# A change to a kernel

A Trainium2 kernel in raw Bass. Each change is traced through the code before it is run; then its result is given, and at the end why.

## The inputs

From the reference program:

~~~python
D_MODEL = 1024
BATCH = 1
SEQ = 512
DEPTH = 2
N_A_LAYERS = DEPTH // 2
N_B_LAYERS = DEPTH - N_A_LAYERS
HEAD_DIM = 64
SB_HEADS = D_MODEL // HEAD_DIM
NSA_HEADS = D_MODEL // HEAD_DIM
NSA_KV_GROUPS = 4
NSA_HPG = NSA_HEADS // NSA_KV_GROUPS
CMP_LEN = 32
CMP_STRIDE = 16
CMP_HIDDEN = 256
SEL_LEN = 64
SEL_TOPK = 16
WINDOW = 512
D_FF = 4 * D_MODEL
ROPE_THETA = 500000.0
ROT_DIM = HEAD_DIM // 4
Q_BLOCK = 128
NORM_EPS = 1e-5
NEG = -1e30
FORCED_SCORE = 1e6
DEPTH_2 = 1
N_META = 16
GRID_W = 64
EPS = 1e-6
A_HEADS = 8
A_HEAD_DIM = 64
A_QK_WIDTH = A_HEADS * 2 * A_HEAD_DIM
A_V_WIDTH = A_HEADS * 2 * A_HEAD_DIM
B_HEADS = 8
B_KV_HEADS = 2
B_GROUP = B_HEADS // B_KV_HEADS
B_HEAD_DIM = 128
B_Q_WIDTH = B_HEADS * B_HEAD_DIM
B_KV_WIDTH = B_KV_HEADS * B_HEAD_DIM
ROPE_THETA_2 = 10000.0
SPLITS = (A_QK_WIDTH, A_QK_WIDTH, A_V_WIDTH, B_Q_WIDTH, B_KV_WIDTH, B_KV_WIDTH, D_MODEL, D_MODEL)
IN_WIDTH = sum(SPLITS)
N_EXPERTS = 16
EXPERT_FF = 512
CAPACITY_FACTOR = 2
def setup_inputs(seed=0):
    out = dict(first_inputs(seed))
    for name, value in second_inputs(seed + 1).items():
        if name != "x":
            out[name + "_2"] = value
    return out
def setup_inputs(seed=0):
    import zlib
    import numpy as np
    out = dict(_drawn_inputs(seed))
    spreads = {}
    factors = {'kv_norm': 8.0,
     'nsa_gate_b': 3.86,
     'g_mix_2': 3.503,
     'lambda_q1_2': 8.0,
     'lambda_k1_2': 3.312,
     'lambda_q2_2': 2.902,
     'g_subln_2': 5.089,
     'g_qnorm_2': 8.0,
     'g_knorm_2': 8.0,
     'g_ffn_2': 3.475}
    for name, (base, spread) in spreads.items():
        noise = np.random.default_rng([zlib.crc32(name.encode()), seed]).standard_normal(out[name].shape)
        drawn = base * np.exp(spread * noise) if base else spread * noise
        out[name] = __import__('jax').numpy.asarray(drawn.astype(out[name].dtype))
    for name, factor in factors.items():
        out[name] = (out[name] * factor).astype(out[name].dtype)
    return out
~~~

## The kernel

This version passes the check below. Parts that the changes do not touch are left out, as marked.

~~~python
from contextlib import ExitStack, contextmanager
# ... lines 2 to 8 stand in the diff
KT = D // P
SEQ = 512
QT = SEQ // P
META = 16
L2 = SEQ + META
T2 = QT + 1
CH2 = L2 // 2
# ... lines 16 to 22 stand in the diff
CAUSAL_AT = [sum(CAUSAL_COLS[:i]) for i in range(QT)]
CAUSAL = sum(CAUSAL_COLS)
GROUPS = 4
# ... lines 26 to 32 left out
PROB_AT = [0, P, 3 * P, 6 * P]
# ... lines 34 to 40 left out
O_TAIL = 128
EXPERTS, CAP, EXPERT_FF = 16, 2 * L2 // 16, 512
# ... lines 43 to 46 left out
class Tally:
    def __init__(self, sem):
        self.sem, self.n, self.turn, self.per, self.start = sem, 0, None, 0, 0
    def inc(self, ins):
        ins.then_inc(self.sem, 1)
        self.n += 1
# ... lines 53 to 55 left out
def loop(eng, count, **per):
    tallies = per.pop("tallies", [])
    with eng.Fori(0, count) as turn:
        for t, k in tallies:
            t.turn, t.per, t.start = turn, k, t.n
        yield turn
        for t, k in tallies:
            assert t.n - t.start == k, (t.n - t.start, k)
            t.n, t.turn = t.start + k * count, None
class Ring:
# ... lines 66 to 68 left out
    def load(self, sp, name, sources, turns=1):
# ... lines 70 to 73 left out
        for j, s in enumerate(sources):
            slot = (self.at + j) % RING
            waits.append((slot, self.loads[slot], per[slot] + 1))
            per[slot] += s is not None
        self.plan[name] = [(slot, base, k, per[slot]) for slot, base, k in waits]
        def turn_loads(turn):
            for j, s in enumerate(sources):
                if s is None:
                    continue
                slot = (self.at + j) % RING
                sp.wait_ge(self.free, self.at + turn * n + j + 1)
                dst, src = s(self.tile[:, slot, :], turn)
                sp.dma_start(dst, src).then_inc(self.loaded[slot], 16)
# ... lines 87 to 92 left out
        for slot in range(RING):
            self.loads[slot] += per[slot] * turns
    def wait(self, pe, name, j, turn=0):
        slot, base, k, per = self.plan[name][j]
        pe.wait_ge(self.loaded[slot], (turn * per + base + k) * 16)
        return self.tile[:, slot, :]
def cols_tile(w, n_tile):
    def source(slot, turn):
        return (slot.rearrange("p (k n) -> p k n", n=P),
                w[:, bass.ds(n_tile(turn) * P, P)].rearrange("(k p) n -> p k n", p=P))
    return source
def rows_tiles(w, row_tile, col, width=512):
    k = D // width
    def source(slot, turn):
        return (slot.rearrange("p (k n) -> p k n", n=width),
                w[bass.ds(row_tile(turn) * P, k * P), bass.ds(col(turn), width)].rearrange("(k p) n -> p k n", p=P))
    return source
def build_program(nc, A, C, out):
    ctx = ExitStack()
    with ctx:
        def sb(name, shape, dt=F32, stack=ctx):
            return stack.enter_context(nc.sbuf_tensor(name, shape, dt))
        def sem(name):
            return ctx.enter_context(nc.semaphore(name))
        h = sb("h", [P, T2, D])
        xT = sb("xT", [P, KT, L2])
        ring_tile = sb("ring_tile", [P, RING, D])
# ... lines 120 to 122 left out
        gains = sb("gains", [P, 7, KT])
        ssq = sb("ssq", [P, T2])
# ... lines 125 to 130 stand in the diff
        st = ExitStack()
        qT = sb("qT", [P, 2, SEQ], stack=st)
# ... lines 133 to 139 left out
        past01 = sb("past01", [P, P], stack=st)
        past_neg = sb("past_neg", [P, P], stack=st)
# ... lines 142 to 149 stand in the diff
        blocks = sb("blocks", [P, 2, CMP_KT, GROUPS * N_CMP], stack=st)
        pos_rows = sb("pos_rows", [2 * CMP_KT, P], stack=st)
# ... lines 152 to 184 left out
        st = ExitStack()
# ... lines 186 to 214 left out
        st = ExitStack()
# ... lines 216 to 233 left out
        pick_no = sb("pick_no", [CAP, EXPERTS], U32, stack=st)
        no_get = sb("no_get", [CAP, 2, 1], U32, stack=st)
        no_put = sb("no_put", [CAP, 2, 1], U32, stack=st)
        aff_now = sb("aff_now", [CAP, 2, 1], stack=st)
        xs = sb("xs", [CAP, 2, D], stack=st)
# ... lines 239 to 241 left out
        hid_T = sb("hid_T", [P, 2, FT, CAP], stack=st)
        ys = sb("ys", [CAP, 2, D], stack=st)
# ... lines 244 to 249 stand in the diff
        h_upd = sem("h_upd")
        dve_step, act_step = sem("dve_step"), sem("act_step")
        norm_sq, norm_ms, norm_sd, norm_xn, norm_tp, norm_ev = (sem(f"norm_{s}") for s in ("sq", "ms", "sd", "xn", "tp", "ev"))
# ... lines 253 to 259 stand in the diff
        cmp_blk, cmp_mm, cmp_uu, cmp_ee, cmp_hh, cmp_kv, cmp_out = (
            sem(f"cmp_{s}") for s in ("blk", "mm", "uu", "ee", "hh", "kv", "out"))
        gate_mm, gate_x, gate_in = (sem(f"gate_{s}") for s in ("mm", "x", "in"))
        ns_grp, ns_q, ns_qe, ns_s, ns_m, ns_p, ns_f, ns_tt, ns_t, ns_o, ns_oe = (
            sem(f"ns_{s}") for s in ("grp", "q", "qe", "s", "m", "p", "f", "tt", "t", "o", "oe"))
        b2_in, b2_T, b2_ready = sem("b2_in"), sem("b2_T"), sem("b2_ready")
        lam_d, lam_e = sem("lam_d"), sem("lam_e")
        df_pj, df_pe, df_s, df_m, df_p, df_f, df_tt, df_t, df_o, df_sq, df_ms, df_v, df_sd, df_oe = (
            sem(f"df_{s}") for s in ("pj", "pe", "s", "m", "p", "f", "tt", "t", "o", "sq", "ms", "v", "sd", "oe"))
        br_mm, br_sig, br_m = (sem(f"br_{s}") for s in ("mm", "sig", "m"))
        gq_b, gq_br, gq_x, gq_sd, gq_s, gq_m, gq_p, gq_f, gq_tt, gq_t, gq_o, gq_oe = (
            sem(f"gq_{s}") for s in ("b", "br", "x", "sd", "s", "m", "p", "f", "tt", "t", "o", "oe"))
        moe_in, u_row, h_out, y_in = (sem(s) for s in ("moe_in", "u_row", "h_out", "y_in"))
        ex_done = sem("ex_done")
        u_out = [sem(f"u_out{k}") for k in range(2)]
        ex_x = [sem(f"ex_x{k}") for k in range(2)]
        rt_l, rt_x, rt_e, rt_a, rt_at, rt_s, rt_st, rt_oh, rt_pk, rt_in = (
            sem(f"rt_{s}") for s in ("l", "x", "e", "a", "at", "s", "st", "oh", "pk", "in"))
        ex_no, ex_xt, ex_xe, ex_gu, ex_sg, ex_h, ex_ht, ex_he, ex_y, ex_ye, ex_out = (
            sem(f"ex_{s}") for s in ("no", "xt", "xe", "gu", "sg", "h", "ht", "he", "y", "ye", "out"))
        ring = Ring(ring_tile, loaded, slot_free)
        NSA_CONST = 16 * 10
        B2_CONST, MOE_CONST = 16 * 12, 16 * 3
        NORM_TILES = [QT] * 6 + [T2] * 2 + [QT]
# ... lines 284 to 299 stand in the diff
            sp.wait_ge(out_sem, 16)
        ALL_CONST = 16 * (QT + 4 + 7)
        @block.sync
        def _(sp):
# ... lines 304 to 306 left out
            for dst, src in ((ident, C["ident"]), (tri_neg, C["tri_neg"]), (past01, C["past01"]), (past_neg, C["past_neg"])):
                sp.dma_start(dst[:, :], src[:, :]).then_inc(const_in, 16)
# ... lines 309 to 312 left out
            def pair(p):
                return [cols_tile(wq, lambda t: p(t)), cols_tile(wq, lambda t: KT + p(t)),
# ... lines 315 to 321 left out
            sp.wait_ge(h_upd, H_BEFORE[2])
            for dst, src in ((pos_rows[:, :], A["cmp_pos"].rearrange("c (k l) d -> (c k) (l d)", l=2)),
                             (cmp_w2[:, :, :, :], A["cmp_w2"].rearrange("c (e p) d -> p c e d", p=P)),
                             (gate_w[:, :, :], A["nsa_w_q"][0][:, D:D + N_GATES].rearrange("(k p) n -> p k n", p=P)),
# ... lines 326 to 328 left out
                sp.dma_start(dst, src).then_inc(nsa_in, 16)
            sp.dma_start(gain_bc[:, :], A["final_norm"].partition_broadcast(P)).then_inc(gain_in, 16)
            ring.load(sp, "kv", [cols_tile(A["nsa_w_kv"], lambda t, j=j: j) for j in range(12)])
            ring.load(sp, "cmp", [rows_tiles(A["cmp_w1"][c], lambda t, k=k: 4 * k, lambda t: 0, CMP_HID)
                                  for c in range(2) for k in range(CMP_KT // 4)])
            wq = A["nsa_w_q"][0]
            ring.load(sp, "nsa", [cols_tile(wq, lambda t: t * 2), None, None, None,
                                  cols_tile(wq, lambda t: t * 2 + 1), None, None, None], GROUPS)
            ring.load(sp, "nsa_o", [rows_tiles(A["nsa_w_o"][0], lambda t, k=k: 2 * k, lambda t, n=n: 512 * n)
# ... lines 338 to 344 stand in the diff
                             (lam_in[:, 0, :], A["lambda_q1_2"][0].partition_broadcast(P)),
                             (lam_in[:, 1, :], A["lambda_k1_2"][0].partition_broadcast(P)),
                             (lam_in[:, 2, :], A["lambda_q2_2"][0].partition_broadcast(P)),
                             (lam_in[:, 3, :], A["lambda_k2_2"][0].partition_broadcast(P))):
                sp.dma_start(dst, src).then_inc(b2_in, 16)
            w = A["w_in_2"][0]
            def head(p):
                return [cols_tile(w, lambda t, c=c: c + p(t)) for c in (W_IN["qa"], W_IN["ka"], W_IN["va"])] + [None]
            def branch(name, gate, out_w):
                pairs = [(cols_tile(w, lambda t, n=n: gate + t * 4 + n), cols_tile(out_w, lambda t, n=n: t * 4 + n)) for n in range(4)]
                ring.load(sp, name, [s for p in pairs for s in p], 2)
            ring.load(sp, "df_first", head(lambda t: 0))
            ring.load(sp, "df_loop", head(lambda t: t * 2 + 1) + head(lambda t: t * 2 + 2), HEADS2 // 2 - 1)
            ring.load(sp, "df_last", head(lambda t: HEADS2 - 1))
# ... lines 359 to 364 left out
            sp.wait_ge(h_upd, H_FFN)
            for dst, src in ((router_w[:, :, :], A["w_router_2"][0].rearrange("(k p) n -> p k n", p=P)),
                             (slot_no[:, :], C["slot_no"]), (token_no[:, :], C["token_no"])):
                sp.dma_start(dst, src).then_inc(moe_in, 16)
# ... lines 369 to 382 left out
        def norm_base(u):
            return sum(n for v, n in enumerate(NORM_TILES[:u]) if v not in PLAIN)
        def norm_act(act, u, eps_rows=None):
# ... lines 386 to 389 left out
            act.sem_inc(norm_sq, 1)
# ... lines 391 to 394 left out
        def norm_dve(dve, u, eps):
            base = norm_base(u)
            dve.wait_ge(norm_sq, u + 1)
            dve.tensor_scalar(rstd[:, :], ssq[:, :], 1.0 / D, eps, ALU.mult, ALU.add).then_inc(norm_ms, 1)
            dve.wait_ge(norm_sd, u + 1)
            step(dve, dve.reciprocal(rstd[:, :], rstd[:, :]))
            def scale(t):
                r = P if t < QT else META
                if t >= 2:
                    dve.wait_ge(norm_tp, 2 * (base + t - 1))
                dve.tensor_scalar(xn[0:r, t % 2, :], h[0:r, t, :], rstd[0:r, t:t + 1], None, ALU.mult).then_inc(norm_xn, 1)
            scale(0)
            for t in range(NORM_TILES[u]):
# ... lines 408 to 410 left out
                for c in range(2):
                    dve.wait_ge(norm_tp, 2 * (base + t) + c + 1)
# ... lines 413 to 418 stand in the diff
                r = P if t < QT else META
                pe.wait_ge(norm_xn, base + t + 1)
                if t >= 2:
                    pe.wait_ge(norm_ev, 2 * (base + t - 1))
                for c in range(2):
# ... lines 424 to 426 left out
                    last.then_inc(norm_tp, 1)
            pe.wait_ge(norm_ev, 2 * (base + NORM_TILES[u]))
        def plain_norm_dve(dve, u, eps, tiles):
            dve.wait_ge(norm_sq, u + 1)
            dve.tensor_scalar(rstd[:, :], ssq[:, :], 1.0 / D, eps, ALU.mult, ALU.add).then_inc(norm_ms, 1)
            dve.wait_ge(norm_sd, u + 1)
            step(dve, dve.reciprocal(rstd[:, :], rstd[:, :]))
            for t in range(tiles):
                dve.scalar_tensor_tensor(h[:, t, :], h[:, t, :], rstd[:, t:t + 1], gain_bc[:, :], ALU.mult, ALU.mult).then_inc(h_upd, 1)
        KV_ROT = {4: 0, 5: 1, 8: 2, 9: 3}
        def kv_pe(pe):
            pe.wait_ge(nsa_in, NSA_CONST)
            pe.transpose(bank[7][:, 0:2 * CMP_KT], pos_rows[:, :], ident[0:2 * CMP_KT, 0:2 * CMP_KT]).then_inc(pos_T, 1)
            def tile(n):
                slot = ring.wait(pe, "kv", n)
# ... lines 442 to 450 left out
                pe.sem_inc(slot_free, 1)
# ... lines 452 to 465 left out
            for c in range(2):
                for k in range(CMP_KT):
                    w = ring.wait(pe, "cmp", c * 4 + k // 4).rearrange("p (k n) -> p k n", n=CMP_HID)
# ... lines 469 to 473 left out
                    if k == CMP_KT - 1:
                        last.then_inc(cmp_mm, 1)
                        pe.wait_ge(cmp_mm, c + 1)
                        pe.sem_inc(slot_free, 1)
                    elif k % 4 == 3:
                        last.then_inc(slot_free, 1)
# ... lines 480 to 489 left out
        def kv_dve(dve):
# ... lines 491 to 510 left out
            for br, n0 in ((0, 4), (1, 8)):
                for n in (n0, n0 + 1):
                    dve.wait_ge(kv_mm, n + 1)
                    raw = (rope_a if n % 2 == 0 else rope_b)
                    dve.tensor_copy(raw[:, :], bank[n % 4][:, :]).then_inc(kv_ev, 1)
                for n in (n0, n0 + 1):
                    raw = (rope_a if n % 2 == 0 else rope_b)
# ... lines 518 to 556 left out
        def gates_dve(dve):
            dve.wait_ge(gate_mm, 1)
            dve.tensor_tensor(gates[:, :, :], bank[4][:, 0:QT * N_GATES].rearrange("p (t n) -> p t n", t=QT),
                              gate_b[:, :].unsqueeze(1).broadcast_to([P, QT, N_GATES]), ALU.add).then_inc(gate_x, 1)
# ... lines 561 to 583 left out
        def nsa_pe(pe, g):
            def project(u):
                slot = ring.wait(pe, "nsa", 4 * u, g)
                mm_T(pe, bank[7 - u][:, :], slot, xT[:, :, 0:SEQ]).then_inc(ns_q, 1)
                pe.wait_ge(ns_q, g * 4 + u + 1)
                pe.sem_inc(slot_free, 4)
# ... lines 590 to 592 left out
            def scores(n):
# ... lines 594 to 598 left out
                for k, tiles in enumerate(pieces(br)):
                    pe.wait_ge(ns_p, g * PER_GROUP + piece_before(n, k) + 4)
                    for i in tiles:
                        q, dst = slice(i * P, (i + 1) * P), score_bank(i, br)
# ... lines 603 to 649 left out
        def nsa_act(act, g):
# ... lines 651 to 661 left out
            def take(n):
                _, _, br = unit(n)
                act.wait_ge(ns_tt, g * UNITS + n + 1)
                if br == 0:
                    act.activation(probs_T[0:N_CMP, n % 2, 0:SEQ], bank[3][0:N_CMP, :], ACT.Copy).then_inc(ns_t, 1)
# ... lines 667 to 669 left out
                act.activation(probs_T[:, n % 2, 2 * SEQ:CAUSAL], bank[5][:, 0:256], ACT.Copy).then_inc(ns_t, 1)
# ... lines 671 to 675 left out
        def nsa_dve(dve, g):
            def one(ap):
# ... lines 678 to 682 left out
            dve.tensor_copy(vc_grp[:, :], one(v_cmp[:, bass.ds(g, 1), :])).then_inc(ns_grp, 1)
# ... lines 684 to 694 left out
            def maxima(n):
                br, p = n % BRANCHES, cmp_probs(n)
                for k, tiles in enumerate(pieces(br)):
                    dve.wait_ge(ns_s, g * PER_GROUP + piece(n, k) + 1)
                    if br == 0:
# ... lines 700 to 702 left out
                        dve.tensor_tensor(p, p, top[:, n % 2, :].unsqueeze(2).broadcast_to([P, QT, N_CMP]), ALU.subtract).then_inc(ns_m, 1)
# ... lines 704 to 708 left out
            for n in range(UNITS):
# ... lines 710 to 723 left out
                else:
                    for i in range(QT):
                        rows = probs[:, n % 2, PROB_AT[i]:PROB_AT[i] + P * (i + 1)]
# ... lines 727 to 739 left out
        def half(c):
            return slice(c * CH2, (c + 1) * CH2)
        def project2(pe, name, j, turn, made, taken, no):
            slot = ring.wait(pe, name, j, turn)
# ... lines 744 to 750 left out
        def project_v2(pe, name, j, turn, made, taken, no, slots):
            slot = ring.wait(pe, name, j, turn)
# ... lines 753 to 776 left out
        def weigh2(pe, n, t, u):
            r = rows_of(t)
            dst = bank[6][:, t * P:(t + 1) * P] if t < QT else bank[5][:, O_TAIL:O_TAIL + META]
# ... lines 780 to 787 left out
        def df_pe_head(pe, hd, u, parts):
            parts = iter(parts)
            def scores(t):
# ... lines 791 to 795 left out
                for m in range(2):
                    f = slice(HD * m, HD * m + HD)
                    for c in range(2):
                        dst, k = bank[2 * m + c][0:r, 0:CH2], slice(c * CH2, (c + 1) * CH2)
# ... lines 800 to 906 left out
        def branch_pe(pe, b):
            with loop(pe, 2) as turn:
                for n in range(4):
                    i = turn * 4 + (b * KT + n)
                    for m, src in enumerate((xT, oT)):
                        slot = ring.wait(pe, f"br{b}", 2 * n + m, turn)
# ... lines 913 to 1028 left out
        def gq_dve_turn(dve, kv):
# ... lines 1030 to 1049 left out
            def rotated(tile, c):
# ... lines 1051 to 1053 left out
                dve.wait_ge(dve_step, dve_t.value())
                dst = k2[:, 0, half(c)] if tile == 0 else q2[:, (tile - 1) % 2, half(c)]
# ... lines 1056 to 1070 left out
            def maxima(n):
                r, c = rows_of(n % T2), n % 2
                dve.wait_ge(gq_s, kv * UN + n + 1)
# ... lines 1074 to 1076 left out
            for n in range(UN):
# ... lines 1078 to 1083 left out
                dve.wait_ge(gq_p, kv * UN + n + 3)
# ... lines 1085 to 1096 left out
        def gq_out(dve, kv, j):
            dve.wait_ge(gq_o, kv * Q_PER_KV + j + 1)
# ... lines 1099 to 1101 left out
        def route_pe(pe):
# ... lines 1103 to 1110 left out
            for t in range(T2):
                r = rows_of(t)
                dst = bank[1][0:EXPERTS, t * P:(t + 1) * P] if t < QT else bank[2][0:EXPERTS, 0:META]
# ... lines 1114 to 1131 left out
        def route_dve(dve):
# ... lines 1133 to 1143 left out
            dve.tensor_tensor(logits[:, :, :], logits[:, :, :], wide(lmax[:, :]), ALU.subtract).then_inc(rt_x, 1)
# ... lines 1145 to 1173 left out
            for e in range(EXPERTS):
                if e >= 2:
                    dve.wait_ge(rt_pk, e - 1)
                dve.tensor_tensor(one_hot[:, e % 2, :, :], slot_no[:, :].unsqueeze(1).broadcast_to([P, T2, CAP]),
                                  slot_T[:, :, e:e + 1].broadcast_to([P, T2, CAP]), ALU.is_equal).then_inc(rt_oh, 1)
# ... lines 1179 to 1189 left out
        def ex_up_pe(pe, name, j, turn, i, u):
# ... lines 1191 to 1198 left out
            for m in range(2):
                for k in range(KT):
                    n = m * (KT // 2) + k // 2
                    w = ring.wait(pe, name, j + n, turn).rearrange("p (k n) -> p k n", n=512)
                    last = pe.matmul(bank[2 + m][0:CAP, :], xs_T[:, u, k, :], w[:, k % 2, :], start=(k == 0), stop=(k == KT - 1))
                    if k % 2 and not (m == 1 and k == KT - 1):
                        last.then_inc(slot_free, 1)
            last.then_inc(ex_gu, 1)
            pe.wait_ge(ex_gu, e + 1)
            pe.sem_inc(slot_free, 1)
        def ex_down_pe(pe, name, j, turn, i, u):
# ... lines 1210 to 1217 left out
            for k in range(FT):
                w = ring.wait(pe, name, j + k, turn)
                for n in range(2):
                    last = pe.matmul(bank[5 + n][0:CAP, :], hid_T[:, u, k, :], w[:, 512 * n:512 * n + 512], start=(k == 0), stop=(k == FT - 1))
                if k < FT - 1:
                    last.then_inc(slot_free, 1)
            last.then_inc(ex_y, 1)
            pe.wait_ge(ex_y, e + 1)
            pe.sem_inc(slot_free, 1)
# ... lines 1227 to 1250 left out
        def ex_put(pool, i, u):
# ... lines 1252 to 1258 left out
            pool.sem_inc(ex_done, 1)
# ... lines 1260 to 1265 left out
        def mm_T(pe, dst, slot, src, k0=0, k1=KT):
            w = slot.rearrange("p (k n) -> p k n", n=P)
            for k in range(k0, k1):
                last = pe.matmul(dst, w[:, k, :], src[:, k, :], start=(k == 0), stop=(k == KT - 1))
            return last
        def mm_N(pe, dst, slot, t, r=P):
# ... lines 1272 to 1275 left out
        def sb_project(pe, name, j, turn, p):
            slot = None
            for n, b in ((0, 5), (1, 6)):
                for half in range(2):
                    if half == 0:
                        slot = ring.wait(pe, name, j + n, turn)
                        pe.wait_ge(sb_pe, p * 3 + n + 1)
                    last = mm_T(pe, bank[b][:, :], slot, xT[:, :, 0:SEQ], half * 4, half * 4 + 4)
                    if half:
                        last.then_inc(sb_pj, 1)
                        pe.wait_ge(sb_pj, p * 3 + n + 1)
                        pe.sem_inc(slot_free, 1)
                    yield
            slot = ring.wait(pe, name, j + 2, turn)
            pe.wait_ge(sb_pe, p * 3 + 3)
            for half in range(2):
                for t in (2 * half, 2 * half + 1):
                    last = mm_N(pe, bank[7][:, t * P:(t + 1) * P], slot, t)
                if half:
                    last.then_inc(sb_pj, 1)
                    pe.wait_ge(sb_pj, p * 3 + 3)
                    pe.sem_inc(slot_free, 2)
# ... lines 1298 to 1328 left out
        def w_out_pe(pe):
            for n in range(2):
                for k in range(KT):
                    w = ring.wait(pe, "w_out", n * (KT // 2) + k // 2).rearrange("p (k n) -> p k n", n=512)
                    for t in range(T2):
                        r, i = rows_of(t), n * T2 + t
                        if k == 0 and i >= 8:
                            pe.wait_ge(h_upd, H_X2 + i - 7)
                        last = pe.matmul(bank[i % 8][0:r, :], merged[:, k, t * P:t * P + r], w[:, k % 2, :], start=(k == 0), stop=(k == KT - 1))
# ... lines 1338 to 1344 stand in the diff
        def accumulate_N(pe, name, lhs, kts, tiles, n_base, bank_wait, turn=0, j0=0, per=0):
            for n in range(2):
                for j in range(kts // 2):
                    w = ring.wait(pe, name, j0 + n * (kts // 2) + j, turn).rearrange("p (k n) -> p k n", n=512)
                    for kk in range(2):
                        k = 2 * j + kk
                        for t in range(tiles):
                            last = pe.matmul(bank[4 * (1 - n) + t][:, :], lhs[:, k, t * P:(t + 1) * P], w[:, kk, :],
                                             start=(k == 0), stop=(k == kts - 1))
                            if k == kts - 1:
                                last.then_inc(acc_done, 1)
                    if k == kts - 1:
                        pe.wait_ge(acc_done, turn * per + n_base + (n + 1) * tiles)
# ... lines 1358 to 1376 stand in the diff
            pe.sem_inc(ex_xt, 2)
            pe.wait_ge(const_in, ALL_CONST)
# ... lines 1379 to 1383 left out
            with loop(pe, PAIRS // 2 - 1) as turn:
# ... lines 1385 to 1388 left out
            pe.wait_ge(sb_oe, 2 * PAIRS + 1)
            accumulate_N(pe, "sb_o", oT, KT, QT, 0, None)
            norm_pe(pe, 1)
            ff_pe(pe, 0, UPD)
            norm_pe(pe, 2)
            kv_pe(pe)
            norm_pe(pe, 3)
            gates_pe(pe)
            pe.wait_ge(gate_in, 1)
# ... lines 1398 to 1406 stand in the diff
            norm_pe(pe, 6)
            for _ in df_parts(pe, "df_first", 0, 0, 0):
                pass
            with loop(pe, HEADS2 // 2 - 1) as turn:
                df_pe_head(pe, turn * 2, 0, df_parts(pe, "df_loop", 0, turn, turn * 2 + 1))
                df_pe_head(pe, turn * 2 + 1, 1, df_parts(pe, "df_loop", 4, turn, turn * 2 + 2))
# ... lines 1413 to 1417 left out
            with loop(pe, KV2) as kv:
                gq_pe_turn(pe, kv)
# ... lines 1420 to 1434 left out
        def sb_pair_act(act, p):
            for hh in range(2):
                hd = p * 2 + hh
                for i in range(QT):
                    act.wait_ge(sb_z, hd * QT + i + 1)
                    act_t.inc(act.activation(absz[:, CAUSAL_AT[i]:CAUSAL_AT[i] + CAUSAL_COLS[i]], bank[i][:, 0:CAUSAL_COLS[i]], ACT.Abs))
                act.wait_ge(act_step, act_t.value())
                act_t.inc(act.activation(absz[:, :], absz[:, :], ACT.Exp, scale=-1.0))
                act.wait_ge(act_step, act_t.value())
                act.activation(absz[:, :], absz[:, :], ACT.Ln, bias=1.0).then_inc(sb_l, 1)
                for i in range(QT):
# ... lines 1446 to 1454 stand in the diff
        act_t, dve_t = Tally(act_step), Tally(dve_step)
        @block.scalar
        def _(act):
            act.sem_inc(ff_relu, 4)
            act.sem_inc(ns_p, 3)
            act.sem_inc(ns_t, 1)
            act.sem_inc(df_p, 1)
            act.sem_inc(df_t, 1)
            act.sem_inc(gq_p, 2)
            act.sem_inc(gq_t, 1)
            act.sem_inc(ex_xe, 1)
# ... lines 1466 to 1468 left out
            with loop(act, PAIRS // 2 - 1, tallies=[(act_t, 4 * (QT + 1))]) as turn:
                sb_pair_act(act, turn * 2)
                sb_pair_act(act, turn * 2 + 1)
            sb_pair_act(act, PAIRS - 2)
# ... lines 1473 to 1478 stand in the diff
            kv_act(act)
            norm_act(act, 3)
            gates_act(act)
            with loop(act, GROUPS) as g:
# ... lines 1483 to 1490 stand in the diff
            act.wait_ge(b2_in, B2_CONST)
            act.wait_ge(h_upd, H_X2)
            norm_act(act, 6)
            with loop(act, HEADS2) as hd:
                df_act_head(act, hd)
            branch_act(act, 0)
            with loop(act, KV2) as kv:
                gq_act_turn(act, kv)
            branch_act(act, 1)
            act.wait_ge(h_upd, H_FFN)
# ... lines 1501 to 1503 left out
            with loop(act, EXPERTS // 2 - 1) as turn:
# ... lines 1505 to 1509 left out
        def step(dve, ins):
            dve_t.inc(ins)
            dve.wait_ge(dve_step, dve_t.value())
# ... lines 1513 to 1520 left out
        def sb_pair_dve(dve, p, u, take):
            for hh in range(2):
# ... lines 1523 to 1527 left out
                dve.wait_ge(dve_step, dve_t.value())
# ... lines 1529 to 1539 left out
                dve.tensor_copy(oT[HD * hh:HD * hh + HD, bass.ds(p, 1), 0:SEQ].rearrange("p a n -> p (a n)"),
                                bank[4][0:HD, :]).then_inc(sb_oe, 1)
        def w_out_dve(dve):
# ... lines 1543 to 1549 stand in the diff
            for n in range(2):
                for t in range(QT):
                    dve.wait_ge(acc_done, done + n * QT + t + 1)
# ... lines 1553 to 1563 stand in the diff
            dve.sem_inc(sb_pe, 3)
            dve.sem_inc(sb_oe, 1)
            dve.sem_inc(ff_hid, 2)
            dve.sem_inc(ns_oe, 1)
            dve.sem_inc(df_pe, 1)
            dve.sem_inc(df_v, 1)
            dve.sem_inc(df_oe, 1)
            dve.sem_inc(br_m, 2)
            dve.sem_inc(gq_br, 1)
            dve.sem_inc(gq_oe, 1)
            dve.sem_inc(ex_h, 1)
            dve.sem_inc(ex_he, 1)
            dve.sem_inc(ex_ye, 1)
            dve.sem_inc(ex_done, 2)
            dve_t.inc(dve.memset(ssq[:, :], 0.0))
# ... lines 1579 to 1587 left out
            with loop(dve, PAIRS // 2 - 1, tallies=[(dve_t, 4 * QT)]) as turn:
# ... lines 1589 to 1592 left out
            residual_dve(dve, 0)
            norm_dve(dve, 1, EPS1)
            ff_dve(dve, 0, UPD)
            norm_dve(dve, 2, EPS1)
            kv_dve(dve)
            norm_dve(dve, 3, EPS1)
# ... lines 1599 to 1607 stand in the diff
            norm_dve(dve, 6, EPS2)
            for n in range(6):
                df_take(dve, n, 0, 0)
            with loop(dve, HEADS2 // 2 - 1, tallies=[(dve_t, 2 * (4 * T2 + 2))]) as turn:
# ... lines 1612 to 1616 left out
            with loop(dve, KV2, tallies=[(dve_t, 50)]) as kv:
                gq_dve_turn(dve, kv)
# ... lines 1619 to 1624 left out
            with loop(dve, EXPERTS // 2 - 1, tallies=[(dve_t, 4)]) as turn:
# ... lines 1626 to 1630 left out
            ex_out_dve(dve, EXPERTS // 2 - 1, 0)
            ex_out_dve(dve, EXPERTS // 2 - 1, 1)
            dve.wait_ge(gain_in, 48)
# ... lines 1634 to 1639 stand in the diff
            for t in range(T2):
                r = rows_of(t)
                pool.wait_ge(u_row, t + 1)
# ... lines 1643 to 1649 left out
            with loop(pool, EXPERTS // 2 - 1) as turn:
# ... lines 1651 to 1657 left out
def rope_tables_1():
    f, half = np.float32, 8
# ... lines 1660 to 1668 left out
def rope_tables_2():
    f, half, grid_w = np.float32, HD // 2, 64
# ... lines 1671 to 1719 left out
~~~

## The check

Each version is built for the chip and then run in the instruction-level simulator with its race detector on. The run must end, and the outputs must be finite and agree with the reference within bounds. A version can fail by a data race, a semaphore race, a deadlock, NaN or inf, wrong values, a read of memory that it has not written, or a refusal by the build. The simulator fills memory that was never written with NaN and refuses most reads of bytes that still belong to an earlier tile.

## Change 1, to the kernel above

~~~diff
--- before.py
+++ after.py
@@ -2,7 +2,7 @@
 import numpy as np
 import concourse.bass as bass
 from concourse import mybir
-F32, BF16, F16, U32 = mybir.dt.float32, mybir.dt.bfloat16, mybir.dt.float16, mybir.dt.uint32
+F32, F32R, BF16, F16, U32 = mybir.dt.float32, mybir.dt.float32r, mybir.dt.bfloat16, mybir.dt.float16, mybir.dt.uint32
 ACT, ALU, AX = mybir.ActivationFunctionType, mybir.AluOpType, mybir.AxisListType
 P = 128
 D = 1024
@@ -16,7 +16,9 @@
 HD = 64
 PAIRS = 8
 D_FF = 4096
-FF_HALF = D_FF // 2 // P
+FF_PARTS = 4
+FF_TILES = D_FF // FF_PARTS // P
+SPLITS = 4
 EPS1, EPS2 = 1e-5, 1e-6
 RING = 8
 CAUSAL_COLS = [QT * P - P * i for i in range(QT)]
@@ -125,6 +127,7 @@
         rstd = sb("rstd", [P, T2])
         xn = sb("xn", [P, 2, D])
         oT = sb("oT", [P, KT, L2])
+        one = sb("one", [P, 1])
         gain_bc = sb("gain_bc", [P, D])
         psum = ctx.enter_context(nc.psum_tensor("psum", [P, 8, 512], F32))
         bank = [psum[:, k, :] for k in range(8)]
@@ -142,8 +145,14 @@
         past_neg_bf = sb("past_neg_bf", [P, P], BF16, stack=st)
         st.close()
         st = ExitStack()
-        hid = sb("hid", [P, FF_HALF, SEQ], stack=st)
+        x_hi = sb("x_hi", [P, KT, SEQ], F32R, stack=st)
+        x_lo = sb("x_lo", [P, KT, SEQ], F32R, stack=st)
+        w_hi = sb("w_hi", [P, SPLITS, D], F32R, stack=st)
+        w_lo = sb("w_lo", [P, SPLITS, D], F32R, stack=st)
+        hid_hi = sb("hid_hi", [P, FF_TILES, SEQ], F32R, stack=st)
+        hid_lo = sb("hid_lo", [P, FF_TILES, SEQ], F32R, stack=st)
         relu = sb("relu", [P, 2, SEQ], stack=st)
+        hid_sq = sb("hid_sq", [P, 2, SEQ], stack=st)
         st.close()
         st = ExitStack()
         kv_pairs = sb("kv_pairs", [P, 2, GROUPS, SEQ], stack=st)
@@ -244,6 +253,7 @@
         st.close()
         u_dram = nc.dram_tensor("u_dram", [L2, D], F32).ap()
         y_dram = nc.dram_tensor("y_dram", [L2, D], F32).ap()
+        one_in = sem("one_in")
         const_in, gains_T, gains_in = sem("const_in"), sem("gains_T"), sem("gains_in")
         loaded = [sem(f"slot{k}_loaded") for k in range(RING)]
         slot_free = sem("slot_free")
@@ -253,7 +263,8 @@
         sb_pj, sb_pe, sb_z, sb_l, sb_sp, sb_zi, sb_a, sb_o, sb_oe = (
             sem(f"sb_{s}") for s in ("pj", "pe", "z", "l", "sp", "zi", "a", "o", "oe"))
         acc_done = sem("acc_done")
-        ff_mm, ff_relu, ff_hid = sem("ff_mm"), sem("ff_relu"), sem("ff_hid")
+        ff_mm, ff_relu, ff_hid, ff_w2 = sem("ff_mm"), sem("ff_relu"), sem("ff_hid"), sem("ff_w2")
+        split_x_hi, split_x, split_w_hi, split_w = sem("split_x_hi"), sem("split_x"), sem("split_w_hi"), sem("split_w")
         out_sem = sem("out_sem")
         nsa_in, gain_in = sem("nsa_in"), sem("gain_in")
         kv_mm, kv_ev, kv_rot, kv_k, pos_T, pos_in = (sem(s) for s in ("kv_mm", "kv_ev", "kv_rot", "kv_k", "pos_T", "pos_in"))
@@ -284,16 +295,18 @@
         PLAIN = (5, 8)
         GAIN = {**{u: u for u in range(5)}, 6: 5, 7: 6}
         UPD = 2 * QT
-        H_BEFORE = [0, UPD, 3 * UPD, 3 * UPD, 4 * UPD]
-        H_X2 = 6 * UPD + QT
+        FF_UPD = FF_PARTS * UPD
+        H_BEFORE = [0, UPD, UPD + FF_UPD, UPD + FF_UPD, 2 * UPD + FF_UPD]
+        H_ALL = 2 * UPD + 2 * FF_UPD
+        H_X2 = H_ALL + QT
         H_FFN = H_X2 + 2 * T2
         block = ctx.enter_context(nc.Block())
         def load_ff(sp, m):
             w1, w2 = A["mlp_w1"][m], A["mlp_w2"][m]
             ring.load(sp, f"ff{m}",
-                      [cols_tile(w1, lambda t, j=j: t * FF_HALF + j) for j in range(FF_HALF)]
-                      + [rows_tiles(w2, lambda t, k=k: t * FF_HALF + 2 * k, lambda t, n=n: 512 * n)
-                         for n in range(2) for k in range(FF_HALF // 2)], 2)
+                      [cols_tile(w1, lambda t, j=j: t * FF_TILES + j) for j in range(FF_TILES)]
+                      + [rows_tiles(w2, lambda t, k=k: t * FF_TILES + 2 * k, lambda t, n=n: 512 * n)
+                         for n in range(2) for k in range(FF_TILES // 2)], FF_PARTS)
         def finish(sp):
             sp.wait_ge(h_upd, H_FFN + QT)
             sp.dma_start(out[0].rearrange("(t p) d -> p t d", p=P), h[:, 0:QT, :]).then_inc(out_sem, 16)
@@ -338,7 +351,7 @@
                                     for n in range(2) for k in range(KT // 2)])
             load_ff(sp, 1)
             sp.dma_start(h[0:META, QT, :], A["meta_tokens_2"][:, :]).then_inc(b2_in, 16)
-            sp.wait_ge(h_upd, 6 * UPD)
+            sp.wait_ge(h_upd, H_ALL)
             for dst, src in ((dist[:, :, :], C["dist"]), (cos2[:, :], C["cos2"]), (sin2[:, :], C["sin2"]), (rot2[:, :], C["rot2"]),
                              (head_gain_rows[0:1, :], A["g_subln_2"]), (head_gain_rows[1:2, :], A["g_qnorm_2"]),
                              (head_gain_rows[2:3, :], A["g_knorm_2"]),
@@ -413,6 +426,23 @@
                     src = bank[2 * (t % 2) + c][:, :].rearrange("p (k n) -> p k n", k=4)[:, :, 0:r]
                     dve.tensor_tensor(xT[:, 4 * c:4 * c + 4, t * P:t * P + r], src,
                                       gains[:, GAIN[u], 4 * c:4 * c + 4].unsqueeze(2).broadcast_to([P, 4, r]), ALU.mult).then_inc(norm_ev, 1)
+                if u in SPLIT_NORMS and t:
+                    split_x_dve(dve, u, t - 1)
+            if u in SPLIT_NORMS:
+                split_x_dve(dve, u, QT - 1)
+        SPLIT_NORMS = (1, 4)
+        def x_part(x, t, c):
+            return x[:, 4 * c:4 * c + 4, t * P:(t + 1) * P]
+        def split_x_act(act, u):
+            for t in range(QT):
+                for c in range(2):
+                    act.wait_ge(norm_ev, 2 * (norm_base(u) + t) + c + 1)
+                    act.activation(x_part(x_hi, t, c), x_part(xT, t, c), ACT.Copy).then_inc(split_x_hi, 1)
+        def split_x_dve(dve, u, t):
+            for c in range(2):
+                dve.wait_ge(norm_ev, 2 * (norm_base(u) + t) + c + 1)
+                dve.wait_ge(split_x_hi, 2 * (SPLIT_NORMS.index(u) * QT + t) + c + 1)
+                dve.tensor_tensor(x_part(x_lo, t, c), x_part(xT, t, c), x_part(x_hi, t, c).bitcast(F32), ALU.subtract).then_inc(split_x, 1)
         def norm_pe(pe, u):
             base = norm_base(u)
             for t in range(NORM_TILES[u]):
@@ -1338,7 +1368,7 @@
                         if k == KT - 1:
                             last.then_inc(acc_done, 1)
                     if k == KT - 1:
-                        pe.wait_ge(acc_done, 6 * UPD + (n + 1) * T2)
+                        pe.wait_ge(acc_done, H_ALL + (n + 1) * T2)
                         pe.sem_inc(slot_free, 1)
                     elif k % 2:
                         last.then_inc(slot_free, 1)
@@ -1358,19 +1388,60 @@
                         pe.sem_inc(slot_free, 1)
                     else:
                         last.then_inc(slot_free, 1)
+        def mm3(pe, dst, a_hi, a_lo, b_hi, b_lo, first, final):
+            pe.matmul(dst, a_hi, b_hi, start=first, stop=False)
+            pe.matmul(dst, a_hi, b_lo, start=False, stop=False)
+            return pe.matmul(dst, a_lo, b_hi, start=False, stop=final)
+        FF_SLOTS = 2 * FF_TILES
         def ff_pe(pe, m, upd):
-            with loop(pe, 2) as f:
-                for j in range(FF_HALF):
-                    n = f * FF_HALF + (m * 2 * FF_HALF + j)
-                    slot = ring.wait(pe, f"ff{m}", j, f)
+            def weights(f, j, width):
+                pe.wait_ge(split_w, f * FF_SLOTS + (m * FF_PARTS * FF_SLOTS + j + 1))
+                return [w[:, j % SPLITS, :].rearrange("p (k n) -> p k n", n=width) for w in (w_hi, w_lo)]
+            pe.wait_ge(split_x, 2 * QT * (m + 1))
+            with loop(pe, FF_PARTS) as f:
+                for j in range(FF_TILES):
+                    n = f * FF_TILES + (m * FF_PARTS * FF_TILES + j)
+                    hi, lo = weights(f, j, P)
                     pe.wait_ge(ff_relu, n + 1)
                     if j < QT:
                         pe.wait_ge(h_upd, f * UPD + (upd - UPD + QT + j + 1))
-                    mm_T(pe, bank[j % 4][:, :], slot, xT[:, :, 0:SEQ]).then_inc(ff_mm, 1)
-                    pe.wait_ge(ff_mm, n + 1)
-                    pe.sem_inc(slot_free, 1)
-                pe.wait_ge(ff_hid, f * FF_HALF + (m * 2 + 1) * FF_HALF + 2)
-                accumulate_N(pe, f"ff{m}", hid, FF_HALF, QT, upd, None, f, FF_HALF, UPD)
+                    for k in range(KT):
+                        last = mm3(pe, bank[j % 4][:, :], hi[:, k, :], lo[:, k, :], x_hi[:, k, :], x_lo[:, k, :], k == 0, k == KT - 1)
+                    last.then_inc(ff_mm, 1)
+                pe.wait_ge(ff_hid, f * FF_TILES + ((m * FF_PARTS + 1) * FF_TILES + 2))
+                for n in range(2):
+                    for k in range(FF_TILES):
+                        if k % 2 == 0:
+                            hi, lo = weights(f, FF_TILES + n * (FF_TILES // 2) + k // 2, 512)
+                        for t in range(QT):
+                            rows = slice(t * P, (t + 1) * P)
+                            last = mm3(pe, bank[4 * (1 - n) + t][:, :], hid_hi[:, k, rows], hid_lo[:, k, rows],
+                                       hi[:, k % 2, :], lo[:, k % 2, :], k == 0, k == FF_TILES - 1)
+                            if k == FF_TILES - 1:
+                                last.then_inc(acc_done, 1)
+                        if k % 2 and k < FF_TILES - 1:
+                            last.then_inc(ff_w2, 1)
+        def ff_pool(pool, m, upd):
+            w2_frees = FF_TILES // 2 - 1
+            with loop(pool, FF_PARTS) as f:
+                for j in range(FF_SLOTS):
+                    n = f * FF_SLOTS + (m * FF_PARTS * FF_SLOTS + j)
+                    was = (j - SPLITS) % FF_SLOTS
+                    half, k = (was - FF_TILES) // (FF_TILES // 2), (was - FF_TILES) % (FF_TILES // 2)
+                    part = 0 if j < SPLITS else 1
+                    if was < FF_TILES:
+                        pool.wait_ge(ff_mm, f * FF_TILES + (m * FF_PARTS * FF_TILES + was + 1))
+                    elif k < w2_frees:
+                        pool.wait_ge(ff_w2, f * (2 * w2_frees) + ((m * FF_PARTS + part) * 2 * w2_frees + half * w2_frees + k + 1))
+                    else:
+                        pool.wait_ge(acc_done, f * UPD + (upd + (part - 1) * UPD + (half + 1) * QT))
+                    raw = ring.wait(pool, f"ff{m}", j, f)
+                    hi, lo = w_hi[:, j % SPLITS, :], w_lo[:, j % SPLITS, :]
+                    pool.tensor_tensor(hi, raw, one[:, :].broadcast_to([P, D]), ALU.mult).then_inc(split_w_hi, 1)
+                    pool.wait_ge(split_w_hi, n + 1)
+                    pool.tensor_tensor(lo, raw, hi.bitcast(F32), ALU.subtract).then_inc(split_w, 1)
+                    pool.wait_ge(split_w, n + 1)
+                    pool.sem_inc(slot_free, 1)
         @block.tensor
         def _(pe):
             pe.sem_inc(slot_free, RING)
@@ -1398,9 +1469,9 @@
             with loop(pe, GROUPS) as g:
                 nsa_pe(pe, g)
             pe.wait_ge(ns_oe, 4 * GROUPS + 1)
-            accumulate_N(pe, "nsa_o", oT, KT, QT, 3 * UPD, None)
+            accumulate_N(pe, "nsa_o", oT, KT, QT, H_BEFORE[3], None)
             norm_pe(pe, 4)
-            ff_pe(pe, 1, 4 * UPD)
+            ff_pe(pe, 1, H_BEFORE[4])
             pe.wait_ge(b2_in, B2_CONST)
             pe.transpose(bank[7][:, 0:3], head_gain_rows[:, :], ident[0:3, 0:3]).then_inc(b2_T, 1)
             pe.wait_ge(b2_ready, 1)
@@ -1446,9 +1517,9 @@
                     act.wait_ge(sb_zi, hd * QT + i + 1)
                     act.activation(stick[:, CAUSAL_AT[i]:CAUSAL_AT[i] + CAUSAL_COLS[i]], bank[i][:, 0:CAUSAL_COLS[i]], ACT.Exp).then_inc(sb_a, 1)
         def ff_act(act, m):
-            with loop(act, 2) as f:
-                for j in range(FF_HALF):
-                    n = f * FF_HALF + (m * 2 * FF_HALF + j)
+            with loop(act, FF_PARTS) as f:
+                for j in range(FF_TILES):
+                    n = f * FF_TILES + (m * FF_PARTS * FF_TILES + j)
                     act.wait_ge(ff_mm, n + 1)
                     act.wait_ge(ff_hid, n + 1)
                     act.activation(relu[:, j % 2, :], bank[j % 4][:, :], ACT.Relu).then_inc(ff_relu, 1)
@@ -1473,6 +1544,7 @@
             sb_pair_act(act, PAIRS - 1)
             act.wait_ge(h_upd, H_BEFORE[1])
             norm_act(act, 1)
+            split_x_act(act, 1)
             ff_act(act, 0)
             act.wait_ge(h_upd, H_BEFORE[2])
             norm_act(act, 2)
@@ -1483,8 +1555,9 @@
                 nsa_act(act, g)
             act.wait_ge(h_upd, H_BEFORE[4])
             norm_act(act, 4)
+            split_x_act(act, 4)
             ff_act(act, 1)
-            act.wait_ge(h_upd, 6 * UPD)
+            act.wait_ge(h_upd, H_ALL)
             norm_act(act, 5)
             act.wait_ge(lam_d, 1)
             act.activation(lam[:, :], lam[:, :], ACT.Exp).then_inc(lam_e, 1)
@@ -1543,7 +1616,7 @@
             for n in range(2):
                 for t in range(T2):
                     r = rows_of(t)
-                    dve.wait_ge(acc_done, 6 * UPD + n * T2 + t + 1)
+                    dve.wait_ge(acc_done, H_ALL + n * T2 + t + 1)
                     hs = h[0:r, t, 512 * n:512 * n + 512]
                     dve.tensor_tensor(hs, bank[(n * T2 + t) % 8][0:r, :], hs, ALU.add).then_inc(h_upd, 1)
         def residual_dve(dve, done):
@@ -1553,11 +1626,14 @@
                     hs = h[:, t, 512 * n:512 * n + 512]
                     dve.tensor_tensor(hs, bank[4 * (1 - n) + t][:, :], hs, ALU.add).then_inc(h_upd, 1)
         def ff_dve(dve, m, upd):
-            with loop(dve, 2) as f:
-                for j in range(FF_HALF):
-                    n = f * FF_HALF + (m * 2 * FF_HALF + j)
+            with loop(dve, FF_PARTS, tallies=[(dve_t, 2 * FF_TILES)]) as f:
+                for j in range(FF_TILES):
+                    n = f * FF_TILES + (m * FF_PARTS * FF_TILES + j)
                     dve.wait_ge(ff_relu, n + 5)
-                    dve.tensor_tensor(hid[:, j, :], relu[:, j % 2, :], relu[:, j % 2, :], ALU.mult).then_inc(ff_hid, 1)
+                    r, sq = relu[:, j % 2, :], hid_sq[:, j % 2, :]
+                    dve_t.inc(dve.tensor_tensor(sq, r, r, ALU.mult))
+                    step(dve, dve.tensor_tensor(hid_hi[:, j, :], r, r, ALU.mult))
+                    dve.tensor_tensor(hid_lo[:, j, :], sq, hid_hi[:, j, :].bitcast(F32), ALU.subtract).then_inc(ff_hid, 1)
                 residual_dve(dve, f * UPD + upd)
         @block.vector
         def _(dve):
@@ -1599,9 +1675,9 @@
             gates_dve(dve)
             with loop(dve, GROUPS, tallies=[(dve_t, 44)]) as g:
                 nsa_dve(dve, g)
-            residual_dve(dve, 3 * UPD)
+            residual_dve(dve, H_BEFORE[3])
             norm_dve(dve, 4, EPS1)
-            ff_dve(dve, 1, 4 * UPD)
+            ff_dve(dve, 1, H_BEFORE[4])
             dve.wait_ge(gain_in, 16)
             plain_norm_dve(dve, 5, EPS1, QT)
             ready2_dve(dve)
@@ -1634,6 +1710,12 @@
             plain_norm_dve(dve, 8, EPS2, QT)
         @block.gpsimd
         def _(pool):
+            pool.sem_inc(ff_w2, 2 * (FF_TILES // 2 - 1))
+            pool.memset(one[:, :], 1.0).then_inc(one_in, 1)
+            pool.wait_ge(one_in, 1)
+            for m in range(2):
+                pool.wait_ge(norm_tp, 2 * norm_base(SPLIT_NORMS[m]) + 1)
+                ff_pool(pool, m, UPD if m == 0 else H_BEFORE[4])
             pool.wait_ge(h_upd, H_FFN)
             pool.dma_start(y_dram[0:SEQ, :].rearrange("(t p) d -> p t d", p=P), h[:, 0:QT, :]).then_inc(h_out, 16)
             pool.dma_start(y_dram[SEQ:L2, :], h[0:META, QT, :]).then_inc(h_out, 16)
~~~

### Trace

1. Hunks, in the diff's order.
 - Constants: `F32R` is added, with `FF_PARTS`=4, `FF_TILES`=8 and `SPLITS`=4.
 - Buffers: `one`, `x_hi`, `x_lo`, `w_hi`, `w_lo`, `hid_hi`, `hid_lo` and `hid_sq` appear; `hid` goes.
 - Semaphores: `one_in`, `ff_w2`, `split_x_hi`, `split_x`, `split_w_hi` and `split_w` appear.
 - `H_BEFORE`, `H_ALL` and the ff ring plan are recounted (16 slots × 4 turns).
 - Norms 1 and 4 gain an ACT/DVE split of `xT`.
 - `ff_pe` does three matmuls per product from split tiles in banks 0-7, and no longer frees ring slots.
 - `ff_pool` is new: it waits on the ring, splits weights and increments `slot_free`.
 - `ff_act` and `ff_dve` are recounted; DVE makes a high and a low square. The gpsimd block gets the setup and two `ff_pool` calls.

2. Space. The new ff stack is six tiles of 16384 bytes plus `relu` and `hid_sq` at 4096 each: 106496 bytes. Printed permanent tiles: h 20480, xT 16896, ring 32768, gains 224, ssq and rstd 40, xn 8192, oT 16896, one 4, gain_bc 4096, giving 99596. Together 206092 against about 208 KiB, which leaves about 6,700 bytes. Lines 120-122 are left out; `ident`, used elsewhere as [P, P], would cost 512. A refusal for space is not shown.

3. Recounted constants. UPD=8 and FF_UPD=32, so `H_BEFORE` = 0, 8, 40, 40, 48 and `H_ALL`=80. `acc_done` runs sb_o 8, ff0 40, nsa_o 48, ff1 80. These agree.

4. Does a larger ff stack overwrite a live earlier stage? Pool starts at `norm_tp >= 2 * norm_base(...) + 1`: 9 for m=0 and 33 for m=1. Those are the first transposes of norms 1 and 4, behind `h_upd` 8 and 48. In the other direction, SP's NSA loads wait for `h_upd` 40, after the last matmul has read the split weights. The b2 loads wait for 80. Closed.

5. Split of x. ACT writes `x_hi` after `norm_ev`. DVE waits `split_x_hi` at 2*(index*4+t)+c+1, then writes `x_lo`. PE waits `split_x` 8, then 16. DVE splits t-1 after evacuating t; ACT reaches its split after `norm_act`, so no cycle forms. All `x_hi` bytes are written before the matmuls, ordered through DVE.

6. Split weights, m=0, f=0. For j=0..3, `was`=12..15, half 1, k 0..3: `ff_w2` waits 4, 5, 6 are met by Pool's own credit of 6, and j=3 waits `acc_done` 8, met by sb_o. For j=4..11 the wait is `ff_mm` 1..8. For j=12..14 it is `ff_w2` 7, 8, 9, and j=15 waits `acc_done` 12. At f=1 the first waits are 10, 11, 12, then `acc_done` 16. PE raises `ff_w2` at k=1, 3, 5 for each n, six per part. At f=3, m=1: j=0 waits 3*6+24+4=46, against 6+7*6=48 available by then. The four buffers recycle safely and no cycle appears.

7. Pool dependencies: `lo` waits `split_w_hi` n+1 before it reads `hi`, which meets the Trainium skill's GPSIMD warning that consecutive Pool instructions are not a barrier between its cores. Operands are SBUF, and `one` is written and awaited first. The PE operands are all F32R.

8. Hidden tiles. ACT waits `ff_hid` n+1 with a credit of 2, so `relu` is double-buffered; DVE waits `ff_relu` n+5. `step` waits for both squares before the subtraction. The tally is 2*8=16 a turn, as declared. PE waits `ff_hid` 10 at m=0, f=0, which is 8 plus the credit. `residual_dve` waits `acc_done` before the next turn rewrites `hid_hi`. Closed.

9. PSUM. Banks 0-3 await `ff_relu` n+1 and, for j<4, `h_upd` 5..8 on the first trip, then 13..16. Banks 4-7 are written after those waits, so earlier residual reads are done. One group per bank starts with `k == 0` on the first of three matmuls. Closed.

10. Ring release. Formerly PE made all the printed `slot_free` increments; now Pool makes 64 per ff. Is the handover from PE to Pool ordered? PE's last sb_o release follows its `acc_done` wait, and precedes norm 1's transposes, which Pool awaits. Yes, closed.

11. Is the handover back ordered? Pool ends with `pool.wait_ge(split_w, n + 1)` and then `pool.sem_inc(slot_free, 1)`. PE's `weights` waits on the same `split_w` value, so PE can proceed without that last increment. Earlier Pool increments precede a later `split_w`, so PE knows those; the 64th is followed by no signal except `slot_free` itself.

12. Let A be the ring position of kv load 0. SP waits A+1 for load 0 and A+8 for load 7. Pool's 64th increment brings the count from A+7 to A+8. PE can consume kv load 0, whose wait A+1 does not need that increment, and then issue its kv `pe.sem_inc(slot_free, 1)`. That increment too can bring the count to A+8. Nothing orders the two: `h_upd` 40 descends from `split_w`, and Pool's next wait, `norm_tp` 33, receives rather than sends.

13. Does the time between them close this? Residual and norm 2 lie between, so Pool's increment would normally land far earlier, but that is timing, not a wait. The Trainium skill says engines run in parallel and synchronise only through semaphores. The same shape follows ff1, where the df loads reuse the ring and line 750 and others are left out; the kv printed line suffices.

14. Are the old releases consistent with concern for this? In `kv_pe`, a matmul-attached `slot_free` increment at the end of a group is replaced by `pe.wait_ge(cmp_mm, c + 1)` and a sequencer increment. There each change of incrementer is ordered. The new Pool-to-PE change has no matching wait.

15. Weighing. Deadlock, data layout, space and precision show no fault on the printed lines. The remaining fault is the `slot_free` wait for kv load 7, which either Pool's last release or PE's first kv release can meet. A detector that ignores increment order and joins what actually arrived would let it through, so a pass stays possible. The forecast is a semaphore race at the ff-to-kv handover.

Verdict before the run: it fails with a semaphore race (chance of passing: 42 in 100).

### Result

The version failed with a semaphore race.

~~~text
SemaphoreRace: PE (I-2503) increments semaphore 112:slot_free from 112 to 113 and is not ordered after SP (I-346)'s wait for it >= 112, which can be met by Pool (I-10894) (incremented it to 112) and also by this update: on hardware the wait may pass after either.
~~~

## Trying a fix

Steps 11 and 12 found it. RING plus 40 earlier positions plus 64 ff releases is 112: Pool's last. PE's 113 is the first kv release. PE must learn of Pool's release first; a signal after `ff_pool`'s loop, awaited in `ff_pe`, serves both calls.

~~~diff
--- before.py
+++ after.py
@@ -265,4 +265,5 @@
         acc_done = sem("acc_done")
         ff_mm, ff_relu, ff_hid, ff_w2 = sem("ff_mm"), sem("ff_relu"), sem("ff_hid"), sem("ff_w2")
+        ff_freed = sem("ff_freed")
         split_x_hi, split_x, split_w_hi, split_w = sem("split_x_hi"), sem("split_x"), sem("split_w_hi"), sem("split_w")
         out_sem = sem("out_sem")
@@ -1422,4 +1423,5 @@
                         if k % 2 and k < FF_TILES - 1:
                             last.then_inc(ff_w2, 1)
+            pe.wait_ge(ff_freed, m + 1)
         def ff_pool(pool, m, upd):
             w2_frees = FF_TILES // 2 - 1
@@ -1443,4 +1445,5 @@
                     pool.wait_ge(split_w, n + 1)
                     pool.sem_inc(slot_free, 1)
+            pool.sem_inc(ff_freed, 1)
         @block.tensor
         def _(pe):
~~~

Pool raises `ff_freed` after its 64th release, so every later PE increment of `slot_free` follows all the increments that SP's wait counts. To raise the `ff_freed` that each new wait counts, Pool needs nothing that PE does after that wait, so no cycle arises. The semaphore total rises by one, and the printed declarations appear to leave room. The main risk is a second fault, such as a value bound or a race in a left-out part, that the first stop hid. Chance of passing: 80 in 100.

The patched version passed the check.

The run confirms that awaiting Pool's last release is enough, with no wait on SP's side; it was not run on a chip. The patch cures the fault with real ordering, for both `ff_pool` calls, though no run tested the second alone. It gives up the overlap of Pool's last release with `norm_pe`. `pe.wait_ge(ff_freed, m + 1)` could stand later, before PE's next ring release. The 40 earlier positions, and that it was the first `kv` release that made 113, rest partly on left-out lines.

## Why change 1 failed

The rule comes from the race detector: an increment that a `>=` wait did not count is safe when it is ordered after the wait, or after all the increments that the wait counted; ordered after neither, it races when the wait can also be met by it, as here. In the kernel before the change, every printed `slot_free` increment was PE's, so PE's own order, with the waits on its matmuls before the `pe.sem_inc` releases, supplied the second condition.

On a chip, by the code, only the checker objects at this pair: `split_w` 64 fires when Pool has finished reading slot 7, and PE waited for it, so an early load 7 overwrites nothing needed (not run).

The trace in hindsight. The forecast was right, and steps 11 and 12 decided it. One slip: step 4, "The b2 loads wait for 80"; the `meta_tokens_2` load into `h`, which also increments `b2_in`, is issued before that wait, though it touches no ff tile. The result settles step 13's doubt: usual timing orders nothing. It also settles step 15's about a detector that "joins what actually arrived", since Pool did arrive first and the check still objected. Step 13's second site, after ff1, is guarded in the patched version by the same `pe.wait_ge(ff_freed, m + 1)`, at m=1; its failure was not run. Step 2 rested partly on left-out lines.

To carry over. When a change moves the releases of a counting semaphore to another engine, check at each handover that the new engine's first increment is ordered after the old engine's last one, or after every wait that either could meet; a wait on a signal sent just before the last release does not do it.
